# A change to a kernel

A Trainium2 kernel in Tile. Each change is traced through the code before it is run; then its result is given, and at the end why.

## The inputs

From the reference program:

~~~python
D_MODEL = 1024
BATCH = 1
SEQ = 1024
DEPTH = 1
D_MIX = D_MODEL
ATT_HEADS = 8
ATT_KV_HEADS = 2
ATT_HEAD_DIM = D_MIX // 16
ATT_WIDTH = ATT_HEADS * ATT_HEAD_DIM
ATT_KV_WIDTH = ATT_KV_HEADS * ATT_HEAD_DIM
WINDOW = 128
MLSTM_HEADS = 4
MLSTM_WIDTH = D_MIX - ATT_WIDTH
MLSTM_HEAD_DIM = MLSTM_WIDTH // MLSTM_HEADS
MLSTM_CHUNK = 64
QK_CONV_WIDTH = 4
IN_COLS = ATT_WIDTH + 2 * ATT_KV_WIDTH + 4 * MLSTM_WIDTH + 2 * MLSTM_HEADS
X_HEADS = 4
X_HEAD_DIM = D_MODEL // X_HEADS
MEM_LEN = 256
D_FF = 2816
FFN_CONV_WIDTH = 3
RMS_EPS = 1e-6
NEG_BIG = -1e30
kernel_name = 'hybrid_swa_mlstm_convffn_block'
_drawn_inputs = setup_inputs
def setup_inputs(seed: int = 0) -> dict:
    key = jax.random.key(seed)
    ks = jax.random.split(key, 22)
    f32 = jnp.float32
    def nrm(k, shape, scale):
        return jax.random.normal(k, shape, f32) * scale
    def gain(k, shape):
        return 1.0 + 0.02 * jax.random.normal(k, shape, f32)
    L = DEPTH
    f_bias = jnp.linspace(3.0, 6.0, MLSTM_HEADS, dtype=f32)
    return {
        'x': nrm(ks[0], (BATCH, SEQ, D_MODEL), 1.0),
        'mem': nrm(ks[1], (BATCH, MEM_LEN, D_MODEL), 1.0),
        'norm_mix_g': gain(ks[2], (L, D_MODEL)),
        'w_in': nrm(ks[3], (L, D_MODEL, IN_COLS), D_MODEL ** -0.5),
        'b_gate_if': jnp.concatenate(
            [nrm(ks[4], (L, MLSTM_HEADS), 0.1),
             f_bias[None] + nrm(ks[5], (L, MLSTM_HEADS), 0.1)], axis=-1),
        'conv_qk_w': nrm(ks[6], (L, QK_CONV_WIDTH, 2 * MLSTM_WIDTH), QK_CONV_WIDTH ** -0.5),
        'conv_qk_b': nrm(ks[7], (L, 2 * MLSTM_WIDTH), 0.02),
        'attn_sinks': nrm(ks[8], (L, ATT_HEADS), 0.5),
        'w_out': nrm(ks[9], (L, D_MIX, D_MODEL), D_MIX ** -0.5),
        'norm_xattn_g': gain(ks[10], (L, D_MODEL)),
        'norm_mem_g': gain(ks[11], (L, D_MODEL)),
        'wq_x': nrm(ks[12], (L, D_MODEL, X_HEADS * X_HEAD_DIM), D_MODEL ** -0.5),
        'wkv_x': nrm(ks[13], (L, D_MODEL, 2 * X_HEADS * X_HEAD_DIM), D_MODEL ** -0.5),
        'wo_x': nrm(ks[14], (L, X_HEADS * X_HEAD_DIM, D_MODEL), D_MODEL ** -0.5),
        'norm_ffn_g': gain(ks[15], (L, D_MODEL)),
        'w_up': nrm(ks[16], (L, D_MODEL, 2 * D_FF), D_MODEL ** -0.5),
        'conv_ffn_w': nrm(ks[17], (L, FFN_CONV_WIDTH, D_FF), FFN_CONV_WIDTH ** -0.5),
        'conv_ffn_b': nrm(ks[18], (L, D_FF), 0.02),
        'w_down': nrm(ks[19], (L, D_FF, D_MODEL), D_FF ** -0.5),
        'norm_final_g': gain(ks[20], (D_MODEL,)),
    }
def setup_inputs(seed=0):
    import zlib
    import numpy as np
    out = dict(_drawn_inputs(seed))
    spreads = {}
    factors = {'norm_mix_g': 7.131,
     'conv_qk_b': 42.356,
     'attn_sinks': 39.88,
     'norm_xattn_g': 8.0,
     'norm_mem_g': 8.0,
     'norm_ffn_g': 10.735,
     'conv_ffn_b': 30.078,
     'norm_final_g': 25.684}
    for name, (base, spread) in spreads.items():
        noise = np.random.default_rng([zlib.crc32(name.encode()), seed]).standard_normal(out[name].shape)
        drawn = base * np.exp(spread * noise) if base else spread * noise
        out[name] = jnp.asarray(drawn.astype(out[name].dtype))
    for name, factor in factors.items():
        out[name] = (out[name] * factor).astype(out[name].dtype)
    return out
~~~

## The kernel

This version passes the check below. Parts that the changes do not touch are left out, as marked.

~~~python
from contextlib import ExitStack
import concourse.bass as bass
import concourse.tile as tile
from concourse import mybir
from concourse.masks import make_identity
from concourse._compat import with_exitstack
F32 = mybir.dt.float32
F32R = mybir.dt.float32r
AF = mybir.ActivationFunctionType
ALU = mybir.AluOpType
AX = mybir.AxisListType
PSUM = bass.MemoryType.PSUM
DRAM = bass.MemoryType.DRAM
P = 128
S = 1024
D = 1024
KT = D // P
NB = S // P
HALF = 512
NM = 256
FF = 2816
NFF = FF // P
EPS = 1e-6
AH = 8
HD = 64
MH = 4
MD = 128
XH = 4
SLOT = 1024
WSLOT = 1024
NK = NFF // 2
PIECE = {"A11": 0, "S3": 1, "A12": 2, "A22": 3, "S1": 4, "S2": 5, "S4": 6}
class Pinned:
    on = False
    def __init__(self, tc, eng):
        self.tc, self.eng, self.last = tc, eng, None
    def __getattr__(self, name):
        f = getattr(self.eng, name)
        def call(*a, **k):
            ins = f(*a, **k)
            if Pinned.on:
                self.tc.keep_in_program_order(ins)
                self.last = ins.ins
            return ins
        return call
# ... lines 46 to 51 left out
):
    nc = tc.nc
    V, A, G, T = [Pinned(tc, e) for e in (nc.vector, nc.scalar, nc.gpsimd, nc.tensor)]
    const = ctx.enter_context(tc.tile_pool(name="const", bufs=1))
    wpool = ctx.enter_context(tc.tile_pool(name="wpool", bufs=3))
    big = ctx.enter_context(tc.tile_pool(name="big", bufs=33, reuse_waits="tile"))
    scr = ctx.enter_context(tc.tile_pool(name="scr", bufs=1, space=DRAM))
    mm = ctx.enter_context(tc.tile_pool(name="mm", bufs=3, space=PSUM))
    sm = ctx.enter_context(tc.tile_pool(name="sm", bufs=5, space=PSUM))
    def slot(name, dt=F32, pool=None):
        return (pool or big).tile([P, SLOT], dt, tag="t", name=name)
    def full(name, dt=F32, pool=None):
        return slot(name, dt, pool)[:, :S]
    def ps_mm(name):
        return mm.tile([P, HALF], F32, tag="mm", name=name)
    def ps_sm(name):
        return sm.tile([P, HALF], F32, tag="sm", name=name)
    ident = const.tile([P, P], F32, name="ident")
    make_identity(nc, ident)
    ones = const.tile([P, P], F32, name="ones")
    V.memset(ones, 1.0)
    mhalf = const.tile([P, NB], F32, name="mhalf")
    V.memset(mhalf, -0.5)
    warm = const.tile([P, 1], F32, name="warm")
    A.activation(warm, ones[:, 0:1], AF.Square)
    vec = const.tile([P, 160], F32, name="vec")
    A.dma_start(vec, vectors)
    def col(i):
        return vec[:, i:i + 1]
    G_MIX, G_X, G_MEM, G_FFN, C_QK, B_QK, C_FF, B_FF = 0, 8, 16, 24, 32, 64, 72, 138
    bgate = const.tile([P, 8], F32, name="bgate")
    sink = const.tile([P, 8], F32, name="sink")
    nsink = const.tile([P, 8], F32, name="nsink")
    def small_vectors():
        nc.sync.dma_start(bgate, b_gate_if.partition_broadcast(P).rearrange("q o n -> q (o n)"))
        nc.sync.dma_start(sink, attn_sinks.partition_broadcast(P).rearrange("q o n -> q (o n)"))
    wi = [0]
    def load_w(views, width):
        wi[0] += 1
        raw = wpool.tile([P, WSLOT], F32, tag="raw", name=f"raw{wi[0]}")
        hi = wpool.tile([P, WSLOT], F32R, tag="ws", name=f"whi{wi[0]}", bufs=6)
        lo = wpool.tile([P, WSLOT], F32R, tag="ws", name=f"wlo{wi[0]}", bufs=6)
        for fn, src in views:
# ... lines 95 to 102 left out
    def w_cols(w, c0, n, k0=0, kn=KT):
        src = w[k0 * P:(k0 + kn) * P, c0:c0 + n].rearrange("(k p) c -> p k c", p=P)
        hi, lo = load_w([(lambda t: t.rearrange("p (k c) -> p k c", k=kn), src)], kn * n)
        return [t[:, :kn * n].rearrange("p (k c) -> p k c", k=kn) for t in (hi, lo)]
    def three(ps, whi, wlo, ahi, alo, first, last, wstat=True):
        if wstat:
            T.matmul(ps, lhsT=whi, rhs=ahi, start=first, stop=False)
            T.matmul(ps, lhsT=whi, rhs=alo, start=False, stop=False)
            return T.matmul(ps, lhsT=wlo, rhs=ahi, start=False, stop=last)
        else:
            T.matmul(ps, lhsT=ahi, rhs=whi, start=first, stop=False)
            T.matmul(ps, lhsT=ahi, rhs=wlo, start=False, stop=False)
            return T.matmul(ps, lhsT=alo, rhs=whi, start=False, stop=last)
    last = [None]
    def dense_T(w, act, name, n=S, order=None, mid=None):
# ... lines 118 to 129 left out
        return res
    def split_psum(ps, hi, lo, scale=None):
        if scale is None:
            A.copy(hi, ps)
            V.tensor_tensor(lo, ps, hi.bitcast(F32), op=ALU.subtract)
        else:
            A.activation(hi, ps, AF.Copy, scale=scale)
            V.scalar_tensor_tensor(lo, ps, scale, hi.bitcast(F32), op0=ALU.mult, op1=ALU.subtract)
    def split_full(src, name, eng=V):
        hi, lo = full(name + "h", F32R), full(name + "l", F32R)
        A.copy(hi, src)
        eng.tensor_tensor(lo, src, hi.bitcast(F32), op=ALU.subtract)
        return hi, lo
    def rstd_of(dst, src):
        G.tensor_scalar(dst, src, 1.0 / D, EPS, op0=ALU.mult, op1=ALU.add)
        n = dst.shape[1]
        G.tensor_tensor(dst, dst, mhalf[:, 0:1].broadcast_to([P, n]) if n > NB else mhalf[:, :n], op=ALU.pow)
    xT_d = xT.rearrange("(k p) t -> k p t", p=P)
    x1_d = scr.tile([KT, P, S], F32, name="x1_d")
    x2_d = scr.tile([S, D], F32, name="x2_d")
    pc_d = scr.tile([NFF // 2, 7, P, HALF], F32, name="pc_d")
    gate_d = scr.tile([8, S], F32, name="gate_d")
    r1 = const.tile([P, NB], F32, name="r1")
    hT = [(full(f"hh{k}", F32R), full(f"hl{k}", F32R)) for k in range(KT)]
    ssq = const.tile([P, NB], F32, name="ssq")
    xin = [[full(f"xin{hf}_{s}").rearrange("p (q t) -> p q t", q=2) for s in range(4)] for hf in range(2)]
    vraw = [full(f"vraw{s}")[:, :784].rearrange("p (k c) -> p k c", k=2) for s in range(4)]
    def load_x(hf, s):
        nc.sync.dma_start(xin[hf][s], xT_d[2 * s:2 * s + 2, :, hf * HALF:(hf + 1) * HALF].rearrange("k p t -> p k t"))
    Pinned.on = True
# ... lines 160 to 170 left out
    for _ in range(8):
# ... lines 172 to 174 left out
    def gained(hf, k):
        sl = slice(hf * HALF, (hf + 1) * HALF)
        split_psum(xin[hf][k // 2][:, k % 2, :], hT[k][0][:, sl], hT[k][1][:, sl], col(G_MIX + k))
    def squares(hf, s):
        src = xin[hf][s].rearrange("p q t -> p (q t)")
        if s == 0:
            A.activation(sqs[hf], src, AF.Square)
        else:
            t = wpool.tile([P, WSLOT], F32, tag="raw", name=f"sq1_{hf}_{s}")
            A.activation(t, src, AF.Square)
            V.tensor_tensor(sqs[hf], sqs[hf], t, op=ALU.add)
    def root_mean(hf):
        hs = slice(hf * 4, hf * 4 + 4)
        pr = ps_sm(f"pr1_{hf}")
        for i in range(4):
            for q in range(2):
                T.matmul(pr[:, i:i + 1], lhsT=sqs[hf][:, q * HALF + i * P:q * HALF + (i + 1) * P], rhs=ones[:, 0:1],
                         start=q == 0, stop=q == 1)
        V.tensor_copy(ssq[:, hs], pr[:, 0:4])
        rstd_of(r1[:, hs], ssq[:, hs])
    def root_rows(hf):
        dg = full(f"dg1_{hf}")[:, 0:HALF]
        pr = ps_sm(f"prbc{hf}")
        for i in range(4):
            sl = slice(i * P, (i + 1) * P)
            V.tensor_scalar(dg[:, sl], ident, r1[:, hf * 4 + i:hf * 4 + i + 1], None, op0=ALU.mult)
            T.matmul(pr[:, sl], lhsT=ones, rhs=dg[:, sl], start=True, stop=True)
        V.tensor_copy(rbc[:, hf * HALF:(hf + 1) * HALF], pr)
    vparts = []
    def first_weights(s):
        hi, lo = [full(f"v{q}{s}", F32R)[:, :784].rearrange("p (k c) -> p k c", k=2) for q in ("hi", "lo")]
        A.copy(hi, vraw[s])
        V.tensor_tensor(lo, vraw[s], hi.bitcast(F32), op=ALU.subtract)
        vparts.append((hi, lo))
    vs = full("vs").rearrange("p (i c) -> p i c", c=P)
    gat = const.tile([P, NB, 36], F32, name="gat")
# ... lines 211 to 213 left out
    va_last = const.tile([P, MH, 129], F32, name="va_last")
    G.memset(va_last[:, :, 128:129], 1.0)
    def value_tile(h):
        t = slot(f"va{h}")[:, :(NB - 1) * 129].rearrange("p (c d) -> p c d", c=NB - 1)
        G.memset(t[:, :, 128:129], 1.0)
        va[h] = [t[:, c, :] for c in range(NB - 1)] + [va_last[:, h, :]]
# ... lines 220 to 222 left out
    def first_values(hf, s):
        for k in (2 * s, 2 * s + 1):
            if k == KT - 1:
                root_mean(hf)
            whi, wlo = vparts[s]
            for i in range(4):
                if k == 0:
                    pvg[hf][i] = (ps_mm if hf == 0 and i < 3 else ps_sm)(f"pvg{hf}_{i}")
                sl = slice((hf * 4 + i) * P, (hf * 4 + i + 1) * P)
                three(pvg[hf][i][:, 0:392], whi[:, k % 2, :], wlo[:, k % 2, :], hT[k][0][:, sl], hT[k][1][:, sl],
                      k == 0, k == KT - 1, wstat=False)
    def keep_values(hf):
        for j, ps in enumerate(pvg[hf]):
            i = hf * 4 + j
            for h in (0, 1):
                A.activation(va[h][i][:, 0:128], ps[:, h * P:(h + 1) * P], AF.Copy, scale=r1[:, i:i + 1])
            V.tensor_scalar(vs[:, i, :], ps[:, 256:384], r1[:, i:i + 1], None, op0=ALU.mult)
            for q in range(2):
                V.scalar_tensor_tensor(gat[:, i, 32 * q:32 * q + 4], ps[:, 384 + 4 * q:388 + 4 * q], r1[:, i:i + 1],
                                       bgate[:, 4 * q:4 * q + 4], op0=ALU.mult, op1=ALU.add)
# ... lines 243 to 259 left out
    Pinned.on = False
# ... lines 261 to 263 left out
    cat = [None] * KT
    with ExitStack() as actx:
        ap = actx.enter_context(tc.tile_pool(name="ap", bufs=1, reuse_waits="tile"))
        fg = gat[:, :, 32:36]
        e = const.tile([P, NB, 4], F32, name="e")
        V.scalar_tensor_tensor(e, fg, -1.0, fg, op0=ALU.mult, op1=ALU.max)
        A.activation(e, e, AF.Exp, scale=-1.0)
        z = const.tile([P, NB, 4], F32, name="z")
        V.tensor_scalar(z, e, 2.0, None, op0=ALU.add)
        V.reciprocal(z, z)
        V.tensor_tensor(z, z, e, op=ALU.mult)
        z2 = const.tile([P, NB, 4], F32, name="z2")
        V.tensor_tensor(z2, z, z, op=ALU.mult)
        pl = const.tile([P, NB, 4], F32, name="pl")
# ... lines 278 to 280 left out
        V.scalar_tensor_tensor(pl, pl, 1.0, z, op0=ALU.add, op1=ALU.mult)
        V.tensor_scalar(fg, fg, 0.0, None, op0=ALU.min)
        V.scalar_tensor_tensor(fg, pl, -2.0, fg, op0=ALU.mult, op1=ALU.add)
        tok = const.tile([P, NB, 36], F32, name="tok")
        def gate_rows():
# ... lines 286 to 305 left out
            mprev = const.tile([4, NB], F32, name="mprev")
# ... lines 307 to 315 left out
        def gate_columns(both):
            pg = ps_sm("pgt")
            for i in range(NB):
                T.transpose(pg[:, i * 36:(i + 1) * 36], both[:, i * P:(i + 1) * P], ident[0:36, 0:36])
            V.tensor_copy(tok.rearrange("p c h -> p (c h)"), pg[:, 0:NB * 36])
        bias8 = ap.tile([P, AH, 2 * P], F32, name="bias8")
        dist = full("dist")[:, :2 * P]
        G.iota(dist, pattern=[[-1, 2 * P]], base=P, channel_multiplier=1,
               allow_small_or_imprecise_dtypes=True)
        for h in range(AH):
            V.tensor_scalar(bias8[:, h, :], dist, -8.0 * 2.0 ** -(h + 1), None, op0=ALU.mult)
        G.affine_select(bias8, bias8, pattern=[[0, AH], [-1, 2 * P]], compare_op=ALU.is_ge,
                        fill=-8e30, base=P, channel_multiplier=1)
        G.affine_select(bias8, bias8, pattern=[[0, AH], [1, 2 * P]], compare_op=ALU.is_ge,
                        fill=-8e30, base=-1, channel_multiplier=-1)
        inv = MD ** -0.5
        for h in range(MH):
# ... lines 333 to 379 left out
            W = abc.rearrange("p (c t) -> p c t", t=P)
# ... lines 381 to 388 left out
            C = None
            for hf in range(2):
# ... lines 391 to 395 left out
                sc = ap.tile([P, HALF], F32, tag="w2", name=f"sc{h}_{hf}", bufs=8)
# ... lines 397 to 402 left out
                kt = ap.tile([P, HALF], F32, tag="w2", name=f"kt{h}_{hf}", bufs=8)
# ... lines 404 to 408 left out
                for ci in range(4):
# ... lines 410 to 416 left out
                    if c < NB - 1:
                        pu = pn[:, 256:385]
                        T.matmul(pu, lhsT=kt[:, cs], rhs=va[h][c], start=True, stop=True)
                        Cn = ap.tile([P, 129], F32, tag="C", name=f"C{h}_{c}", bufs=3)
# ... lines 421 to 425 left out
                        C = Cn
                    dn = ap.tile([P, 1], F32, tag="dn", name=f"dn{h}_{c}", bufs=4)
# ... lines 428 to 431 left out
                    ho = ap.tile([P, P], F32, tag="ho", name=f"ho{h}_{c}", bufs=3)
# ... lines 433 to 437 left out
        for ps, h0, nn in dense_T(w_cols(win, 512, P), hT, "pk"):
# ... lines 439 to 447 left out
        held, pos = None, [None]
        for j in range(4):
# ... lines 450 to 454 left out
            for ps, h0, nn in dense_T(wq, hT, f"pq{j}"):
# ... lines 456 to 458 left out
                for g in range(2):
                    gs, os = slice(g * HD, (g + 1) * HD), slice((1 - g) * HD, (2 - g) * HD)
                    A.copy(qT[g][gs, sl], t[gs])
                    V.tensor_tensor(qT[g][os, sl], t[gs], qT[g][gs, sl].bitcast(F32), op=ALU.subtract)
            if j == 2:
                for c in (4, 5):
                    cat[c] = split_full(cat[c], f"c{c}", G if c in (4, 6) else V)
            if j < 3:
                cat[j] = full(f"cat{j}")
            else:
                for c in (6, 7, 0, 1):
                    cat[c] = split_full(cat[c], f"c{c}", G if c in (4, 6) else V)
                cat[j] = full("c3h", F32R), full("c3l", F32R)
            skj = sink.rearrange("p (g j) -> p j g", g=2)[:, j, :]
            nskj = nsink.rearrange("p (g j) -> p j g", g=2)[:, j, :]
            def scores(n0, j=j, qT=qT, skj=skj, nskj=nskj):
                lows = [0 if n else P for n in (n0, n0 + 1)]
                tag = f"{j}_{n0}"
                st = ap.tile([P, 24], F32, tag="st", name=f"st{tag}", bufs=4)
# ... lines 478 to 480 left out
                for g in range(2):
                    gs = slice(g * HD, (g + 1) * HD)
                    pss = ps_sm(f"ps{tag}_{g}").rearrange("p (b c) -> p b c", b=2)
                    sg_ = ap.tile([P, HALF], F32, tag="w2", name=f"sS{tag}_{g}", bufs=8)
# ... lines 485 to 506 left out
            def values(n0, got, j=j):
# ... lines 508 to 513 left out
                for g in range(2):
                    pt = ps_sm(f"pt{tag}_{g}").rearrange("p (b k c) -> p b k c", b=2, k=2)
                    pT = ap.tile([P, HALF], F32, tag="w2", name=f"pT{tag}_{g}", bufs=8)
# ... lines 517 to 551 left out
    ep = ectx.enter_context(tc.tile_pool(name="ep", bufs=6, reuse_waits="tile"))
# ... lines 553 to 555 left out
    for i in range(2):
# ... lines 557 to 559 left out
        rm = const.tile([P, 1], F32, name=f"rm{i}")
        A.activation(sq, t, AF.Square, accum_out=rm)
        rstd_of(rm, rm)
        A.activation(t, t, AF.Copy, scale=rm)
# ... lines 564 to 570 left out
    def split_gain(src, name, gain):
        hi, lo = full(name + "h", F32R), full(name + "l", F32R)
        for h0 in range(0, S, HALF):
            sl = slice(h0, h0 + HALF)
            split_psum(src[:, sl], hi[:, sl], lo[:, sl], gain)
        return hi, lo
    def residual_in(dram, ct, name, pool=None):
        t = full(name, pool=pool)
        nc.sync.dma_start(t, dram[ct])
        return t
    def square_sum(acc, src, first):
        if first:
            A.activation(acc, src, AF.Square)
        else:
            t = full("sqt")
            w = src.shape[1]
            A.activation(t[:, :w], src, AF.Square)
            V.tensor_tensor(acc, acc, t[:, :w], op=ALU.add)
    def rstd_cols(acc, name):
        pr = ps_sm(f"pr_{name}")
        for i in range(NB):
            T.matmul(pr[:, i:i + 1], lhsT=acc[:, i * P:(i + 1) * P], rhs=ones[:, 0:1], start=True, stop=True)
        r = const.tile([P, NB], F32, name=f"r_{name}")
        V.tensor_copy(r, pr[:, 0:NB])
        rstd_of(r, r)
        return r
# ... lines 597 to 602 left out
    for ct in range(KT):
# ... lines 604 to 613 left out
        for ps, h0, nn in dense_T(w, cs_, f"py{ct}", order=order):
# ... lines 615 to 623 left out
    for ct in range(KT):
        for ps, _, nn in dense_T(w_cols(wkv, ct * P, P), hmk, f"pkx{ct}", n=NM):
            split_psum(ps, kx[ct // 4][:, ct % 4, :], kx[2 + ct // 4][:, ct % 4, :])
    vx = [full(f"vx{q}", F32R) for q in range(4)]
    for hf in range(2):
# ... lines 629 to 639 left out
    rxs = const.tile([P, NB], F32, name="rxs")
    V.tensor_scalar(rxs, rx, 1.0 / 16.0, None, op0=ALU.mult)
    nrxs = const.tile([P, NB], F32, name="nrxs")
    V.tensor_scalar(nrxs, rx, -1.0 / 16.0, None, op0=ALU.mult)
    oT = []
    held, at = None, [None]
    with tc.tile_pool(name="xp", bufs=3, reuse_waits="tile") as xp:
        for h in range(XH):
# ... lines 648 to 660 left out
            def scores(i0, h=h, qx=qx):
                tag = f"x{h}_{i0}"
                pss = ps_sm(f"ps{tag}").rearrange("p (i m) -> p i m", i=2)
                st = xp.tile([P, 8], F32, tag="st", name=f"st{tag}", bufs=4)
                mx, nm, sums, rd = [st[:, 2 * q:2 * q + 2] for q in range(4)]
                sS = xp.tile([P, 2, NM], F32, tag="sS", name=f"sS{tag}", bufs=3)
# ... lines 667 to 716 left out
    cp = ctx.enter_context(tc.tile_pool(name="cp", bufs=8, reuse_waits="tile"))
    wup, wdn = w_up[0], w_down[0]
    def pair(name, pool=None):
        return full(name, pool=pool).rearrange("p (q t) -> p q t", q=2)
    def split_block(src, name):
        t = full(name, F32R)
        hi, lo = t[:, 0:HALF], t[:, HALF:S]
        A.copy(hi, src)
        V.tensor_tensor(lo, src, hi.bitcast(F32), op=ALU.subtract)
        return hi, lo
    hidden = []
    acts = {n: [None] * 4 for n in ("B11", "B21", "B22", "T1", "T2", "T3", "T4")}
    banks = [0]
    class Up:
        def __init__(self, f):
            self.f = f
            self.w, self.out = {}, {}
            if self.second is wpool:
                self.c1 = wpool.tile([P, WSLOT], F32, tag="raw", name=f"c1_{f}")
            else:
                self.c1 = full(f"c1_{f}", pool=self.second)
            self.load(self.c1, f * P)
        def load(self, t, c0):
            nc.sync.dma_start(t.rearrange("p (k c) -> p k c", k=KT),
                              wup[:, c0:c0 + P].rearrange("(k p) c -> p k c", p=P))
        def split(self, w, act):
            t = wpool.tile([P, WSLOT], F32R, tag="ws", name=f"w{self.f}_{act}", bufs=6)
            hi, lo = t[:, 0:HALF], t[:, HALF:S]
            A.copy(hi, w)
            (G if self.f < 4 else V).tensor_tensor(lo, w, hi.bitcast(F32), op=ALU.subtract)
            self.w[act] = hi, lo
        def product(self, act):
            banks[0] += 1
            ps = (ps_mm if banks[0] % 8 < 3 else ps_sm)(f"pu{self.f}_{act}")
            hi, lo = self.w[act]
            for k in range(4):
                ks = slice(k * P, (k + 1) * P)
                three(ps, hi[:, ks], lo[:, ks], acts[act][k][0], acts[act][k][1], k == 0, k == 3)
            return ps
        def split_first(self):
            self.split(self.c1[:, 0:HALF], "B11")
            self.split(self.c1[:, HALF:S], "B21")
        def load_second(self):
            if self.second is wpool:
                self.c2 = wpool.tile([P, WSLOT], F32, tag="raw", name=f"c2_{self.f}")
            else:
                self.c2 = full(f"c2_{self.f}", pool=self.second)
            self.load(self.c2, FF + self.f * P)
        def first(self, pool):
            self.space(pool)
            self.ps = self.product("B11")
            self.keep_first()
            self.ps = self.product("B21")
            self.add_second()
        def space(self, pool):
            self.u = full(f"fu{self.f}", pool=pool)
        def keep_first(self):
            A.copy(self.u[:, HALF:S], self.ps)
        def add_second(self):
            V.tensor_tensor(self.u[:, 0:HALF], self.ps, self.u[:, HALF:S], op=ALU.add)
        def sums(self, s12, s34):
            a11, a12 = self.c1[:, 0:HALF], self.c1[:, HALF:S]
            a21, a22 = self.c2[:, 0:HALF], self.c2[:, HALF:S]
            s1, s2, s3, s4 = s12[:, 0, :], s12[:, 1, :], s34[:, 0, :], s34[:, 1, :]
            V.tensor_tensor(s1, a21, a22, op=ALU.add)
            V.tensor_tensor(s2, s1, a11, op=ALU.subtract)
            V.tensor_tensor(s4, a12, s2, op=ALU.subtract)
            V.tensor_tensor(s3, a11, a21, op=ALU.subtract)
            self.s = {"T1": s1, "T2": s2, "B22": s4, "T3": s3, "T4": a22}
        def multiply(self, act):
            if act not in self.w:
                self.split(self.s[act], act)
            self.out[act] = self.product(act)
        def combine(self, act):
            ps = self.out[act]
            if act == "T2":
                self.c = pair(f"c{self.f}", big if self.f < 2 else cp)
            c21, c22 = [self.c[:, q, :] for q in range(2)]
            if act == "T2":
                V.tensor_tensor(c21, ps, self.u[:, HALF:S], op=ALU.add)
                V.tensor_tensor(c22, self.out["T1"], c21, op=ALU.add)
            if act == "B22":
                V.tensor_tensor(self.u[:, HALF:S], ps, c22, op=ALU.add)
            if act == "T3":
                V.tensor_tensor(c22, ps, c22, op=ALU.add)
                V.tensor_tensor(c21, ps, c21, op=ALU.add)
            if act == "T4":
                V.tensor_tensor(c21, ps, c21, op=ALU.add)
                if self.f < NFF - 1:
                    self.end()
        def end(self):
            f, u = self.f, self.u
            acc = full(f"fa{f}", pool=cp)
            A.activation(acc, u, AF.Identity, scale=col(C_FF + 2 * NFF + f), bias=col(B_FF + f))
            for d in (1, 2):
                V.scalar_tensor_tensor(acc[:, d:], u[:, :S - d], col(C_FF + (2 - d) * NFF + f), acc[:, d:],
                                       op0=ALU.mult, op1=ALU.add)
            A.activation(acc, acc, AF.Silu)
            (G if self.f < 4 else V).tensor_tensor(acc, acc, self.c.rearrange("p q t -> p (q t)"), op=ALU.mult)
            hidden.append(acc)
            if f % 2:
                self.hidden_sums(f // 2, *hidden[f - 1:f + 1])
        def hidden_sums(self, kp, a, b):
            queue = nc.sync if kp < NK - 1 else G
            a1, a2, b1, b2 = a[:, 0:HALF], a[:, HALF:S], b[:, 0:HALF], b[:, HALF:S]
            t = full(f"hs{kp}", pool=cp)
            s1, s2 = t[:, 0:HALF], t[:, HALF:S]
            def keep(q, n, src):
                queue.dma_start(pc_d[kp, q:q + n].rearrange("q p c -> p q c"), src.rearrange("p (q c) -> p q c", q=n))
            keep(PIECE["A12"], 2, b)
            V.tensor_tensor(s1, a2, b2, op=ALU.add)
            V.tensor_tensor(s2, s1, a1, op=ALU.subtract)
            keep(PIECE["S1"], 2, t)
            V.tensor_tensor(a2, a1, a2, op=ALU.subtract)
            keep(PIECE["A11"], 2, a)
            V.tensor_tensor(b1, b1, s2, op=ALU.subtract)
            keep(PIECE["S4"], 1, b1)
    ups = []
    xps = [[], []]
    rbs = []
    natural = None
    def normed(hf, k, q):
        t = xps[hf][k][:, q, :]
        V.scalar_tensor_tensor(t, t, col(G_FFN + k + 4 * q), rbs[hf], op0=ALU.mult, op1=ALU.mult)
        return t
    def rms_sums(hf, sqf):
        pr = ps_sm(f"prf{hf}")
        for i in range(4):
            T.matmul(pr[:, i:i + 1], lhsT=sqf[:, i * P:(i + 1) * P], rhs=ones[:, 0:1], start=True, stop=True)
        rf = const.tile([P, 4], F32, name=f"rf{hf}")
        V.tensor_copy(rf, pr[:, 0:4])
        rstd_of(rf, rf)
        return rf
    def rms_rows(hf, rf):
        dg = full(f"dgf{hf}")
        prb = ps_sm(f"prfb{hf}")
        for i in range(4):
            sl = slice(i * P, (i + 1) * P)
            V.tensor_scalar(dg[:, sl], ident, rf[:, i:i + 1], None, op0=ALU.mult)
            T.matmul(prb[:, sl], lhsT=ones, rhs=dg[:, sl], start=True, stop=True)
        rbs.append(dg[:, HALF:S])
        V.tensor_copy(rbs[hf], prb)
    for hf in range(2):
        sl = slice(hf * HALF, (hf + 1) * HALF)
        sqf = full(f"sqf{hf}")[:, :HALF]
        for k in range(4):
            xq = pair(f"x2_{hf}_{k}", cp)
            xps[hf].append(xq)
            nc.sync.dma_start(xq, x1_d.rearrange("(q k) p t -> k p q t", q=2)[k][:, :, sl])
            st = full(f"x2s{hf}_{k}").rearrange("p (q c) -> p q c", q=2)
            for q in range(2):
                ct = k + 4 * q
                whi, wlo = w_cols(wo_x[0], ct * P, P)
                last = hf == 1 and ct == KT - 1
                if last:
                    Pinned.on = True
                    for u in ups:
                        u.split_first()
                ps = ps_mm(f"pyx{hf}_{ct}")
                for kk in range(KT):
                    mmi = three(ps, whi[:, kk, :], wlo[:, kk, :], os_[kk][0][:, sl], os_[kk][1][:, sl],
# ... lines 878 to 881 left out
                if hf == 1 and ct == 0:
                    with tc.issue_after(mmi.ins):
                        rms_rows(0, rf)
                    for q_, n in ((0, "B11"), (1, "B21")):
                        for k_ in range(4):
                            acts[n][k_] = split_block(normed(0, k_, q_), f"{n}_{k_}")
                V.tensor_tensor(xq[:, q, :], ps, xq[:, q, :], op=ALU.add)
                square_sum(sqf, xq[:, q, :], ct == 0)
                if last:
                    ups[0].space(big)
                    ups[0].split(ups[0].s["T1"], "T1")
                    ups[0].ps = ups[0].product("B11")
                def natural(hf=hf, k=k, q=q, ct=ct, sl=sl, src=xq[:, q, :], dst=st[:, q, :]):
                    pt = ps_sm(f"ptn{hf}_{k}_{q}")
                    for i in range(4):
                        T.transpose(pt[:, i * P:(i + 1) * P], src[:, i * P:(i + 1) * P], ident)
                    A.copy(dst, pt)
                    nc.sync.dma_start(x2_d[sl, ct * P:(ct + 1) * P].rearrange("(i p) c -> p i c", p=P),
                                      dst.rearrange("p (i c) -> p i c", c=P))
                if last:
                    natural()
            if hf and k == 1:
                Up.second = big
                for f in range(2):
                    ups.append(Up(f))
                    ups[f].load_second()
                    ups[f].sums(pair(f"s{f}_0"), pair(f"s{f}_1"))
                Up.second = wpool
        rf = rms_sums(hf, sqf)
    u0, u1 = ups
    u2 = Up(2)
    u2.load_second()
    ups.append(u2)
    u0.keep_first()
    u1.split(u1.s["T1"], "T1")
    u0.ps = u0.product("B21")
    rms_rows(1, rf)
    u2.split(u2.c1[:, 0:HALF], "B11")
    u2.split(u2.c1[:, HALF:S], "B21")
    u1.space(big)
    u2.space(big)
    b1, b2 = [[xps[0][k][:, q, :] for k in range(4)] for q in range(2)]
    def block(name, make, engs, between=()):
        lows = []
        for k in range(5):
            if k < 4:
                src = make(k)
                t = full(f"{name}_{k}", F32R)
                hi, lo = t[:, 0:HALF], t[:, HALF:S]
                A.copy(hi, src)
                acts[name][k] = hi, lo
                lows.append((lo, src, hi))
            if k:
                lo, src, hi = lows[k - 1]
                engs[k - 1].tensor_tensor(lo, src, hi.bitcast(F32), op=ALU.subtract)
            if k < len(between):
                between[k]()
    def less_b1(q):
        def make(k):
            V.tensor_tensor(b1[k], normed(1, k, q), b1[k], op=ALU.subtract)
            return b1[k]
        return make
    def make_t3(k):
        t = xps[1][k][:, 0, :]
        V.tensor_tensor(t, xps[1][k][:, 1, :], t, op=ALU.subtract)
        return t
    def make_t4(k):
        V.tensor_tensor(b2[k], b2[k], b1[k], op=ALU.subtract)
        return b2[k]
    def multiply(act):
        for u in (u0, u1):
            u.multiply(act)
    def combine(act):
        for u in (u0, u1):
            u.combine(act)
    def start(u, act):
        u.ps = u.product(act)
    def sides(act):
        for u in (u0, u1):
            u.split(u.s[act], act)
    start(u1, "B11")
    block("T1", less_b1(0), (V, G, V, V), (
        u0.add_second,
        lambda: (u1.keep_first(), start(u1, "B21"), start(u2, "B11")),
        lambda: u1.add_second(),
        lambda: (u2.keep_first(), start(u2, "B21")),
        lambda: sides("T2"),
    ))
    multiply("T1")
    block("T2", less_b1(1), (V, G, V, V), (
        lambda: None,
        u2.add_second,
        lambda: sides("B22"),
    ))
    multiply("T2")
    block("B22", lambda k: xps[1][k][:, 1, :], (G, V, G, V))
    block("T3", make_t3, (V, G, V, V), (lambda: sides("T3"),))
    combine("T2")
    multiply("B22")
    block("T4", make_t4, (G, V, G, V), (lambda: None, lambda: sides("T4")))
    combine("B22")
    multiply("T3")
    u2.sums(pair("s2_0", cp), pair("s2_1", cp))
    u2.split(u2.s["T1"], "T1")
    combine("T3")
    multiply("T4")
    combine("T4")
    Pinned.on = False
    def following():
        u = Up(len(ups))
        ups.append(u)
        u.split_first()
        u.load_second()
        u.first(cp)
    for f in range(2, NFF):
        if f > 2:
            ups[f].sums(pair(f"s{f}_0"), pair(f"s{f}_1"))
        for act in ("T1", "T2", "B22", "T3", "T4"):
            ups[f].multiply(act)
            if act != "T1":
                ups[f].combine(act)
        if f < NFF - 1:
            following()
    xr_ = []
    for i in range(NB):
        xr_.append(full(f"x2n{i}"))
        nc.sync.dma_start(xr_[i], x2_d[i * P:(i + 1) * P, :])
    gfb = full("gfb")
    nc.sync.dma_start(gfb, norm_final_g.partition_broadcast(P))
    cols = [slice(0, HALF), slice(HALF, S)]
    U = [pair(f"U{i}") for i in range(2)]
    U = [U[i // 2][:, i % 2, :] for i in range(4)]
    kept = {}
    def rows(kp, odd, h):
        k = 2 * kp + odd
        return wdn[k * P:(k + 1) * P, cols[h]]
    def step(name, piece, kp):
        raw = full(f"dr{name}_{kp}")
# ... lines 1020 to 1023 left out
        if name in ("P5", "P7"):
            other = wpool.tile([P, WSLOT], F32, tag="raw", name=f"do{name}_{kp}")[:, 0:HALF]
# ... lines 1026 to 1034 left out
        hi, lo = [wpool.tile([P, WSLOT], F32R, tag="ws", name=f"d{q}{name}_{kp}", bufs=6) if ring
                  else full(f"d{q}{name}_{kp}", F32R) for q in "hl"]
        A.copy(hi, raw)
        V.tensor_tensor(lo, raw, hi.bitcast(F32), op=ALU.subtract)
        return hi, lo
    def bank(name):
        banks[0] += 1
        return (ps_mm if banks[0] % 8 < 3 else ps_sm)(name)
    def along(ps, i, parts, kp):
        hi, lo = parts
        sl = slice(i * P, (i + 1) * P)
        three(ps, hi[:, HALF:S], lo[:, HALF:S], hi[:, sl], lo[:, sl], kp == 0, kp == NK - 1, wstat=False)
    todo = []
    def work(n):
        while todo and n:
            todo.pop(0)()
            n -= 1
    def multiply_all(name, piece):
        ps = [bank(f"pd{name}_{i}") for i in range(4)]
# ... lines 1054 to 1064 left out
    def later(f, *a):
        todo.append(lambda: f(*a))
    def add(i, h, src, op=ALU.add):
        x = xr_[i][:, cols[h]]
        V.tensor_tensor(x, x, src, op=op)
    ots, mss = {}, {}
    def half_done(i, h, early):
        if i not in ots:
            ots[i] = full(f"ot{i}", pool=cp), full(f"sq{i}", pool=cp)
            mss[i] = const.tile([P, 2], F32, name=f"ms{i}", tag="ms", bufs=8)
        ot, sq = ots[i]
        A.activation(sq[:, cols[h]], xr_[i][:, cols[h]], AF.Square, scale=D ** -0.5, accum_out=mss[i][:, h:h + 1])
        if early:
            G.tensor_scalar(mss[i][:, h:h + 1], mss[i][:, h:h + 1], EPS, None, op0=ALU.add)
            G.tensor_tensor(ot[:, cols[h]], xr_[i][:, cols[h]], gfb[:, cols[h]], op=ALU.mult)
    def root(i):
        ms = mss[i]
        G.tensor_tensor(ms[:, 0:1], ms[:, 1:2], ms[:, 0:1], op=ALU.add)
        G.tensor_tensor(ms[:, 0:1], ms[:, 0:1], mhalf[:, 0:1], op=ALU.pow)
    def finish(i, early):
        ot, r3 = ots[i][0], mss[i][:, 0:1]
        late = 1 - early
        V.scalar_tensor_tensor(ot[:, cols[late]], xr_[i][:, cols[late]], r3, gfb[:, cols[late]],
                               op0=ALU.mult, op1=ALU.mult)
        A.activation(ot[:, cols[early]], ot[:, cols[early]], AF.Copy, scale=r3)
        for h in (late, early):
            (A if h == early and i == NB - 1 else nc.sync).dma_start(
                out[0][i * P:(i + 1) * P, cols[h]], ot[:, cols[h]])
# ... lines 1093 to 1117 left out
    ps = [bank(f"pdP4_{i}") for i in range(4)]
# ... lines 1119 to 1124 left out
    Pinned.on = True
# ... lines 1126 to 1133 left out
    Pinned.on = False
_OUTS = [((1, 1024, 1024), 'float32')]
def kernel(**inputs):
# ... lines 1137 to 1146 left out
    first = _np.concatenate([win[:, 1792:2048], win[:, 640:768], win[:, 2816:2824]], axis=1)
# ... lines 1148 to 1157 left out
    for name, v in ins.items():
        v = _np.ascontiguousarray(v)
        arrays[f"in_{name}_dram"] = v
        args.append(nc.dram_tensor(f"in_{name}_dram", v.shape, _mybir.dt.from_np(v.dtype), kind="ExternalInput").ap())
    for i, (shape, dtype) in enumerate(_OUTS):
        dt = _mybir.dt.from_np(_np.dtype(dtype))
        args.append(nc.dram_tensor(f"out_{i}_dram", shape, dt, kind="ExternalOutput").ap())
# ... lines 1165 to 1170 left out
~~~

## The check

Each version is built for the chip and then run in the instruction-level simulator with its race detector on. The run must end, and the outputs must be finite and agree with the reference within bounds. A version can fail by a data race, a semaphore race, a deadlock, NaN or inf, wrong values, a read of memory that it has not written, or a refusal by the build. The simulator fills memory that was never written with NaN and refuses most reads of bytes that still belong to an earlier tile. Tile gives a tile its slot at its first write; tiles of one tag take their slots in the order in which the code first writes them, while other ready work may be reordered; a deadlock over slots is found when the kernel is built.

## Change 1, to the kernel above

~~~diff
--- before.py
+++ after.py
@@ -135,10 +135,10 @@
         else:
             A.activation(hi, ps, AF.Copy, scale=scale)
             V.scalar_tensor_tensor(lo, ps, scale, hi.bitcast(F32), op0=ALU.mult, op1=ALU.subtract)
-    def split_full(src, name, eng=V):
+    def split_full(src, name):
         hi, lo = full(name + "h", F32R), full(name + "l", F32R)
         A.copy(hi, src)
-        eng.tensor_tensor(lo, src, hi.bitcast(F32), op=ALU.subtract)
+        V.tensor_tensor(lo, src, hi.bitcast(F32), op=ALU.subtract)
         return hi, lo
     def rstd_of(dst, src):
         G.tensor_scalar(dst, src, 1.0 / D, EPS, op0=ALU.mult, op1=ALU.add)
@@ -462,12 +462,12 @@
                     V.tensor_tensor(qT[g][os, sl], t[gs], qT[g][gs, sl].bitcast(F32), op=ALU.subtract)
             if j == 2:
                 for c in (4, 5):
-                    cat[c] = split_full(cat[c], f"c{c}", G if c in (4, 6) else V)
+                    cat[c] = split_full(cat[c], f"c{c}")
             if j < 3:
                 cat[j] = full(f"cat{j}")
             else:
                 for c in (6, 7, 0, 1):
-                    cat[c] = split_full(cat[c], f"c{c}", G if c in (4, 6) else V)
+                    cat[c] = split_full(cat[c], f"c{c}")
                 cat[j] = full("c3h", F32R), full("c3l", F32R)
             skj = sink.rearrange("p (g j) -> p j g", g=2)[:, j, :]
             nskj = nsink.rearrange("p (g j) -> p j g", g=2)[:, j, :]
@@ -743,7 +743,7 @@
             t = wpool.tile([P, WSLOT], F32R, tag="ws", name=f"w{self.f}_{act}", bufs=6)
             hi, lo = t[:, 0:HALF], t[:, HALF:S]
             A.copy(hi, w)
-            (G if self.f < 4 else V).tensor_tensor(lo, w, hi.bitcast(F32), op=ALU.subtract)
+            V.tensor_tensor(lo, w, hi.bitcast(F32), op=ALU.subtract)
             self.w[act] = hi, lo
         def product(self, act):
             banks[0] += 1
@@ -753,27 +753,12 @@
                 ks = slice(k * P, (k + 1) * P)
                 three(ps, hi[:, ks], lo[:, ks], acts[act][k][0], acts[act][k][1], k == 0, k == 3)
             return ps
-        def split_first(self):
-            self.split(self.c1[:, 0:HALF], "B11")
-            self.split(self.c1[:, HALF:S], "B21")
         def load_second(self):
             if self.second is wpool:
                 self.c2 = wpool.tile([P, WSLOT], F32, tag="raw", name=f"c2_{self.f}")
             else:
                 self.c2 = full(f"c2_{self.f}", pool=self.second)
             self.load(self.c2, FF + self.f * P)
-        def first(self, pool):
-            self.space(pool)
-            self.ps = self.product("B11")
-            self.keep_first()
-            self.ps = self.product("B21")
-            self.add_second()
-        def space(self, pool):
-            self.u = full(f"fu{self.f}", pool=pool)
-        def keep_first(self):
-            A.copy(self.u[:, HALF:S], self.ps)
-        def add_second(self):
-            V.tensor_tensor(self.u[:, 0:HALF], self.ps, self.u[:, HALF:S], op=ALU.add)
         def sums(self, s12, s34):
             a11, a12 = self.c1[:, 0:HALF], self.c1[:, HALF:S]
             a21, a22 = self.c2[:, 0:HALF], self.c2[:, HALF:S]
@@ -782,27 +767,37 @@
             V.tensor_tensor(s2, s1, a11, op=ALU.subtract)
             V.tensor_tensor(s4, a12, s2, op=ALU.subtract)
             V.tensor_tensor(s3, a11, a21, op=ALU.subtract)
-            self.s = {"T1": s1, "T2": s2, "B22": s4, "T3": s3, "T4": a22}
-        def multiply(self, act):
+            self.s = {"B22": s4, "T3": s3, "B11": a11, "B21": a12, "T1": s1, "T2": s2, "T4": a22}
+        def ready(self, act):
             if act not in self.w:
                 self.split(self.s[act], act)
+        def multiply(self, act):
+            self.ready(act)
             self.out[act] = self.product(act)
         def combine(self, act):
             ps = self.out[act]
+            if act == "B22":
+                self.u = full(f"fu{self.f}", pool=big if self.f < 3 else cp)
+                A.copy(self.u[:, 0:HALF], ps)
+            if act == "T3":
+                self.c = pair(f"c{self.f}", big)
+                A.copy(self.c[:, 1, :], ps)
+            u12, u11, c22, c21 = self.u[:, 0:HALF], self.u[:, HALF:S], None, None
+            if act != "B22":
+                c22, c21 = [self.c[:, q, :] for q in range(2)]
+            if act == "B11":
+                A.copy(c22, ps)
+            if act == "B21":
+                V.tensor_tensor(u11, ps, c22, op=ALU.add)
             if act == "T2":
-                self.c = pair(f"c{self.f}", big if self.f < 2 else cp)
-            c21, c22 = [self.c[:, q, :] for q in range(2)]
-            if act == "T2":
-                V.tensor_tensor(c21, ps, self.u[:, HALF:S], op=ALU.add)
+                V.tensor_tensor(c22, ps, c22, op=ALU.add)
+                V.tensor_tensor(c21, c21, c22, op=ALU.add)
+                V.tensor_tensor(u12, u12, c22, op=ALU.add)
+                V.tensor_tensor(u12, self.out["T1"], u12, op=ALU.add)
                 V.tensor_tensor(c22, self.out["T1"], c21, op=ALU.add)
-            if act == "B22":
-                V.tensor_tensor(self.u[:, HALF:S], ps, c22, op=ALU.add)
-            if act == "T3":
-                V.tensor_tensor(c22, ps, c22, op=ALU.add)
-                V.tensor_tensor(c21, ps, c21, op=ALU.add)
             if act == "T4":
                 V.tensor_tensor(c21, ps, c21, op=ALU.add)
-                if self.f < NFF - 1:
+                if 2 < self.f < NFF - 1:
                     self.end()
         def end(self):
             f, u = self.f, self.u
@@ -812,7 +807,7 @@
                 V.scalar_tensor_tensor(acc[:, d:], u[:, :S - d], col(C_FF + (2 - d) * NFF + f), acc[:, d:],
                                        op0=ALU.mult, op1=ALU.add)
             A.activation(acc, acc, AF.Silu)
-            (G if self.f < 4 else V).tensor_tensor(acc, acc, self.c.rearrange("p q t -> p (q t)"), op=ALU.mult)
+            V.tensor_tensor(acc, acc, self.c.rearrange("p q t -> p (q t)"), op=ALU.mult)
             hidden.append(acc)
             if f % 2:
                 self.hidden_sums(f // 2, *hidden[f - 1:f + 1])
@@ -852,10 +847,10 @@
         prb = ps_sm(f"prfb{hf}")
         for i in range(4):
             sl = slice(i * P, (i + 1) * P)
-            V.tensor_scalar(dg[:, sl], ident, rf[:, i:i + 1], None, op0=ALU.mult)
+            A.activation(dg[:, sl], ident, AF.Copy, scale=rf[:, i:i + 1])
             T.matmul(prb[:, sl], lhsT=ones, rhs=dg[:, sl], start=True, stop=True)
         rbs.append(dg[:, HALF:S])
-        V.tensor_copy(rbs[hf], prb)
+        A.copy(rbs[hf], prb)
     for hf in range(2):
         sl = slice(hf * HALF, (hf + 1) * HALF)
         sqf = full(f"sqf{hf}")[:, :HALF]
@@ -871,7 +866,8 @@
                 if last:
                     Pinned.on = True
                     for u in ups:
-                        u.split_first()
+                        u.ready("B22")
+                        u.ready("T3")
                 ps = ps_mm(f"pyx{hf}_{ct}")
                 for kk in range(KT):
                     mmi = three(ps, whi[:, kk, :], wlo[:, kk, :], os_[kk][0][:, sl], os_[kk][1][:, sl],
@@ -882,15 +878,17 @@
                 if hf == 1 and ct == 0:
                     with tc.issue_after(mmi.ins):
                         rms_rows(0, rf)
-                    for q_, n in ((0, "B11"), (1, "B21")):
-                        for k_ in range(4):
-                            acts[n][k_] = split_block(normed(0, k_, q_), f"{n}_{k_}")
+                    for k_ in range(4):
+                        b22 = normed(0, k_, 1)
+                        acts["B22"][k_] = split_block(b22, f"B22_{k_}")
+                        if k_ % 2 == 0:
+                            t3 = pair(f"t3_{k_}")
+                        V.tensor_tensor(t3[:, k_ % 2, :], b22, normed(0, k_, 0), op=ALU.subtract)
+                        acts["T3"][k_] = split_block(t3[:, k_ % 2, :], f"T3_{k_}")
                 V.tensor_tensor(xq[:, q, :], ps, xq[:, q, :], op=ALU.add)
                 square_sum(sqf, xq[:, q, :], ct == 0)
                 if last:
-                    ups[0].space(big)
-                    ups[0].split(ups[0].s["T1"], "T1")
-                    ups[0].ps = ups[0].product("B11")
+                    ups[0].multiply("B22")
                 def natural(hf=hf, k=k, q=q, ct=ct, sl=sl, src=xq[:, q, :], dst=st[:, q, :]):
                     pt = ps_sm(f"ptn{hf}_{k}_{q}")
                     for i in range(4):
@@ -909,99 +907,92 @@
                 Up.second = wpool
         rf = rms_sums(hf, sqf)
     u0, u1 = ups
+    u0.combine("B22")
     u2 = Up(2)
     u2.load_second()
     ups.append(u2)
-    u0.keep_first()
-    u1.split(u1.s["T1"], "T1")
-    u0.ps = u0.product("B21")
+    u0.multiply("T3")
+    u2.sums(pair("s2_0"), pair("s2_1"))
+    u1.multiply("B22")
     rms_rows(1, rf)
-    u2.split(u2.c1[:, 0:HALF], "B11")
-    u2.split(u2.c1[:, HALF:S], "B21")
-    u1.space(big)
-    u2.space(big)
-    b1, b2 = [[xps[0][k][:, q, :] for k in range(4)] for q in range(2)]
-    def block(name, make, engs, between=()):
+    u0.combine("T3")
+    u1.combine("B22")
+    u1.multiply("T3")
+    u2.ready("B22")
+    u1.combine("T3")
+    u2.multiply("B22")
+    u2.ready("T3")
+    u2.combine("B22")
+    u2.multiply("T3")
+    b12, b22, b11, b21 = [[xps[hf][k][:, q, :] for k in range(4)] for hf in range(2) for q in range(2)]
+    def block(name, make, between=(), pools=(None,) * 4):
         lows = []
         for k in range(5):
             if k < 4:
                 src = make(k)
-                t = full(f"{name}_{k}", F32R)
+                t = full(f"{name}_{k}", F32R, pool=pools[k])
                 hi, lo = t[:, 0:HALF], t[:, HALF:S]
                 A.copy(hi, src)
                 acts[name][k] = hi, lo
                 lows.append((lo, src, hi))
             if k:
                 lo, src, hi = lows[k - 1]
-                engs[k - 1].tensor_tensor(lo, src, hi.bitcast(F32), op=ALU.subtract)
+                V.tensor_tensor(lo, src, hi.bitcast(F32), op=ALU.subtract)
             if k < len(between):
                 between[k]()
-    def less_b1(q):
+    def less(dst, a, b):
         def make(k):
-            V.tensor_tensor(b1[k], normed(1, k, q), b1[k], op=ALU.subtract)
-            return b1[k]
+            V.tensor_tensor(dst[k], a[k], b[k], op=ALU.subtract)
+            return dst[k]
         return make
-    def make_t3(k):
-        t = xps[1][k][:, 0, :]
-        V.tensor_tensor(t, xps[1][k][:, 1, :], t, op=ALU.subtract)
-        return t
-    def make_t4(k):
-        V.tensor_tensor(b2[k], b2[k], b1[k], op=ALU.subtract)
-        return b2[k]
-    def multiply(act):
-        for u in (u0, u1):
+    three_ups = (u0, u1, u2)
+    def ready(act):
+        return [lambda u=u: u.ready(act) for u in three_ups]
+    def all_of(act):
+        for u in three_ups:
             u.multiply(act)
-    def combine(act):
-        for u in (u0, u1):
+        for u in three_ups:
             u.combine(act)
-    def start(u, act):
-        u.ps = u.product(act)
-    def sides(act):
-        for u in (u0, u1):
-            u.split(u.s[act], act)
-    start(u1, "B11")
-    block("T1", less_b1(0), (V, G, V, V), (
-        u0.add_second,
-        lambda: (u1.keep_first(), start(u1, "B21"), start(u2, "B11")),
-        lambda: u1.add_second(),
-        lambda: (u2.keep_first(), start(u2, "B21")),
-        lambda: sides("T2"),
-    ))
-    multiply("T1")
-    block("T2", less_b1(1), (V, G, V, V), (
-        lambda: None,
-        u2.add_second,
-        lambda: sides("B22"),
-    ))
-    multiply("T2")
-    block("B22", lambda k: xps[1][k][:, 1, :], (G, V, G, V))
-    block("T3", make_t3, (V, G, V, V), (lambda: sides("T3"),))
-    combine("T2")
-    multiply("B22")
-    block("T4", make_t4, (G, V, G, V), (lambda: None, lambda: sides("T4")))
-    combine("B22")
-    multiply("T3")
-    u2.sums(pair("s2_0", cp), pair("s2_1", cp))
-    u2.split(u2.s["T1"], "T1")
-    combine("T3")
-    multiply("T4")
-    combine("T4")
+    nothing = lambda: None
+    block("B11", lambda k: normed(1, k, 0), [nothing, nothing] + ready("B11")[:2] + [lambda: u2.combine("T3")])
+    all_of("B11")
+    block("B21", lambda k: normed(1, k, 1), [nothing] + ready("B21"))
+    all_of("B21")
+    block("T1", less(b12, b12, b11), [nothing] + ready("T1"))
+    all_of("T1")
+    block("T2", less(b22, b22, b12), [nothing] + ready("T2"))
+    for u in three_ups:
+        u.multiply("T2")
+    for u in three_ups:
+        u.ready("T4")
+    block("T4", less(b21, b21, b22), pools=(None, None, cp, cp))
+    def ahead(f):
+        u = Up(f)
+        u.load_second()
+        u.sums(pair(f"s{f}_0"), pair(f"s{f}_1"))
+        ups.append(u)
+    for u in three_ups:
+        u.combine("T2")
+    for u in three_ups:
+        u.multiply("T4")
+    ahead(3)
+    for act in ("B22", "T3"):
+        ups[3].ready(act)
+    for u in three_ups:
+        u.combine("T4")
     Pinned.on = False
-    def following():
-        u = Up(len(ups))
-        ups.append(u)
-        u.split_first()
-        u.load_second()
-        u.first(cp)
-    for f in range(2, NFF):
-        if f > 2:
-            ups[f].sums(pair(f"s{f}_0"), pair(f"s{f}_1"))
-        for act in ("T1", "T2", "B22", "T3", "T4"):
+    for f in range(3, NFF):
+        for act in ("B22", "T3"):
             ups[f].multiply(act)
-            if act != "T1":
-                ups[f].combine(act)
+            ups[f].combine(act)
+        if f == 3:
+            for u in three_ups:
+                u.end()
         if f < NFF - 1:
-            following()
+            ahead(f + 1)
+        for act in ("B11", "B21", "T1", "T2", "T4"):
+            ups[f].multiply(act)
+            ups[f].combine(act)
     xr_ = []
     for i in range(NB):
         xr_.append(full(f"x2n{i}"))
~~~

### Trace

1. The hunks in order.
 - `split_full` loses `eng`. Two callers, for `c4` to `c7`, `c0` and `c1`, drop the argument. Tag "t" of `big`.
 - `Up.split` puts its subtract on V. Tag "ws" of `wpool`.
 - `split_first`, `first`, `space`, `keep_first` and `add_second` go.
 - `sums` now also names B11 and B21. `ready` is new, and `combine` is rewritten: `fu{f}` is in `big` for f < 3, else `cp`, and `c{f}` is always in `big`.
 - `end` puts its multiply on V and runs from `combine` only for 2 < f < 21.
 - `rms_rows` moves to A.
 - In the hf loop, acts B22 and T3 are built from half 0, with `t3_0` and `t3_2`. `ready` and `multiply` of B22 replace the B11 work.
 - The pinned section is rewritten for three Ups: `s2_*` moves to `big`, `T4_2` and `T4_3` go to `cp`, and `ahead(3)` is added.
 - The main loop runs f = 3..21 with the three `end()` calls inside f == 3.

2. `split_full`: are there leftover callers that pass an engine? The two printed callers are both edited. The new operands are `src` and `hi` in SBUF on V, which is legal. Closed by `cat[c] = split_full(cat[c], f"c{c}")`.

3. Algebra: does the exchange of the token halves still give the right product? `b12, b22, b11, b21` unpacks as xps (0,q0), (0,q1), (1,q0), (1,q1). Then T1 = b12-b11, T2 = b22-T1, T4 = b21-T2 and T3 = b22-b12. With P3 = S4·B22, P7 = S3·T3, P1 = A11·B11, P2 = A12·B21, P5 = S1·T1, P6 = S2·T2 and P4 = A22·T4, `combine` gives:
 - B22: u12 = P3. T3: c21 = P7. B11: c22 = P1. B21: u11 = P2+P1.
 - T2: c22 = P1+P6, c21 = P7+P1+P6, u12 = P3+P1+P6+P5, c22 = P5+P7+P1+P6.
 - T4: c21 gains P4.

 These are the Winograd outputs, with u12 in `u[:, 0:HALF]` (half 0) and c22 in `c[:, 0, :]` (half 0). The values are right.

4. Is any half normed twice, or read before it is normed? `normed(0, k_, 1)` and `normed(0, k_, 0)` each run once per k_. `normed(1, k, 0)` runs in block B11 and `normed(1, k, 1)` in block B21. T3 is taken before T1 overwrites b12. B22 is split before T2 overwrites b22. In `combine("T3")` the write to `self.c` comes first, and `self.u` exists from B22. `combine("T1")` does nothing, so the bank of `out["T1"]` stays until T2.

5. Operand legality in the new lines: `V.tensor_tensor(c22, ps, c22)` has one PSUM input, and so does `V.tensor_tensor(u12, self.out["T1"], u12)`. The PSUM page of the Trainium skill allows a VectorE instruction one PSUM tensor input. `A.copy(rbs[hf], prb)` reads PSUM from ScalarE, which is allowed. G never gets a PSUM operand.

6. PSUM slots: three T1 products stay while three T2 products are made, so six banks of 3+5. `banks[0] % 8 < 3` gives 3 mm and 5 sm in any eight consecutive products. The T4 products are emitted after `u.combine("T2")` of all three, so their banks come free from earlier instructions. No cycle here.

7. `cp` slots: eight `x2_*` tiles fill it. `T4_2` is first written after make(0) and make(1), each of which reads `b22[k]` for the last time, so `x2_0_0` and `x2_0_1` are releasable by then. `T4_2` and `T4_3` stay to f = 21, leaving six slots.

8. `big` slots: 33 of tag "t". The tiles live after the last output projection can be counted in order.
 - Acts B22 and T3: 8. `s0_*`, `s1_*`: 4. `c1_0`, `c2_0`, `c1_1`, `c2_1`: 4, because `Up.second = big` for f < 2. `s2_*`: 2.
 - `fu0..2`: 3. `c0..2`: 3. `dgf1`: 1.
 - `s0_1`, `s1_1` and `s2_1` hold only s3 and s4, so they die with `ready("T3")`: minus 3.
 - With B11 (4) and B21 (4) the total is 30.
 - After B21, `dgf1`, `c1_0` and `c1_1` die: 27. T1 makes 31.
 - T2_0 makes 32 and T2_1 makes 33. Then `ready` of u0 frees `s0_0`, so T2_2 fits. u1 frees `s1_0` for T2_3, and u2 then frees `s2_0`: 32.
 - `ready("T4")` frees `c2_0` and `c2_1`: 30. `T4_0` and `T4_1` make 32.

9. Cross-check by name at that point: acts are 7 × 4 = 28, less the two in `cp`, so 26. `fu0..2` and `c0..2` add 6. Total 32, so one slot is free. The passing code gives a calibration: 28 acts, `fu0`, `fu1`, `fu2`, `c0`, `c1` = 33, with `s2_*` in `cp`. That fits exactly.

10. What does `ahead(3)` need? `u.sums(pair(f"s{f}_0"), pair(f"s{f}_1"))` takes both pairs from `big`. The write of s1 gives `s3_0` slot 33. The write of s4, `V.tensor_tensor(s4, a12, s2, ...)`, is the first write of `s3_1` and needs a 34th.

11. Can one of the 33 be released before that write? The 26 acts are read by `ups[f].multiply(act)` up to f = 21. `s3_0` is read by the later T1 and T2 splits. `fu0..2` are read by `A.activation(acc, u, ...)` in `end()`, and `c0..2` by the multiply at its end. For f < 3 `combine("T4")` no longer calls `end()`, by `if 2 < self.f < NFF - 1`. Those calls sit in `if f == 3:` after `multiply` and `combine` of B22 and T3.

12. Could the scheduler hoist `end()` of u0 in front? Its `acc` `fa0` is in `cp`, first written after `fu3` in the same tag. `fu3` is first written by `combine("B22")` of f = 3, whose product needs the split of s4, which lives in `s3_1`. In addition, `c0` needs `u0.combine("T4")`, a pinned V instruction behind the blocked V write. So `s3_1` waits for `fu0` or a `c`, these wait for `fa0`, `fa0` for `fu3`, and `fu3` for `s3_1`: a closed cycle.

13. Remaining place: for f ≥ 4 the loop would hold 26 acts, `s_f` (2), `s_{f+1}` (2) and two `c`, 32 in all, which fits. `hidden` is appended 0, 1, 2, 3 in order. Neither place adds a fault.

14. Weighing: the arithmetic, PSUM and operand rules hold. The 34-tile demand on 33 slots at `ahead(3)` is certain on every schedule and is met when the build allocates slots, before anything runs. The forecast is a deadlock over `big` slots.

Verdict before the run: it deadlocks (chance of passing: 6 in 100).

### Result

The version deadlocked.

~~~text
DeadlockException: Deadlock detected!
Tile c2_4_7342 (needed by I-7343, InstDMACopy from kernel.py::740) is waiting for a slot of tag 'raw' of pool 'wpool' (bufs=3); all of that tag's slots are held by c1_3_7264, c1_4_7340, c2_3_7266.
Tile s3_1_7269 (needed by I-7272, InstTensorTensor from kernel.py::40) is waiting for a slot of tag 't' of pool 'big' (bufs=33); all of that tag's slots are held by B11_0_6922, B11_1_6925, B11_2_6929, B11_3_6936, B21_0_6991, B21_1_6994, B21_2_7001, B21_3_7008, B22_0_6416, B22_1_6426, B22_2_6435, B22_3_6445, T1_0_7058, T1_1_7061, T1_2_7068, T1_3_7075, T2_0_7122, T2_1_7125, T2_2_7132, T2_3_7139, T3_0_6422, T3_1_6431, T3_2_6441, T3_3_6450, T4_0_7195, T4_1_7198, c0_6868, c1_6888, c2_6943, fu0_6819, fu1_6870, fu2_6906, s3_0_7268.
If the tiles on a line above must be live at the same time, raise bufs= for their tag or give some of them another tag.
  line 1156, in kernel: with _tile.TileContext(nc) as tc:
~~~

## Trying a fix

Steps 10 to 12 found this: s3_1 is the 34th tile for the 33 listed holders in `big`, and `fu0` to `fu2` cannot leave first. The wait of `c2_4` on `raw` follows from the stalled f = 3 work. Only s3_1 needs another place; `cp` has room.

~~~diff
--- before.py
+++ after.py
@@ -970,5 +970,5 @@
         u = Up(f)
         u.load_second()
-        u.sums(pair(f"s{f}_0"), pair(f"s{f}_1"))
+        u.sums(pair(f"s{f}_0"), pair(f"s{f}_1", cp if f == 3 else None))
         ups.append(u)
     for u in three_ups:
~~~

After block T4 the eight `x2_*` tiles are dead, so `cp` holds `T4_2`, `T4_3` and six free slots; `s3_1` takes one and dies at `ready("T3")`, before `fu3`. The remaining risk is `c3`: `big` is still full at 33, so its first write waits for a holder to be released, for instance by an `end()`. That work is unpinned and needs only `cp`, so it can be scheduled first. Left-out lines after the loop add a smaller risk. Chance of passing: 80 in 100.

The patched version passed the check.

The run confirms that moving `s3_1` alone to `cp` is enough for the check; the patched version was not run on a chip. It cures the fault: with `ahead(3)` the live tiles of `big` now come to 33. It gives up one `cp` slot until `s3_1` is released and takes back no part of the change. The pass does not show whether `c3` waited as forecast. By the count, moving `s3_0` to `cp` in its place would also leave 33 tiles in `big`; that was not run.

## Why change 1 failed

The rule comes from the check's text: a tile takes its slot at its first write, and tiles of one tag keep the code's order of first writes. A full ring therefore needs a holder whose release does not depend on the waiting write. Before the change, `combine("T4")` called `end()` for Ups 0 and 1 at once, so `fu0`, `fu1`, `c0` and `c1` were on their way out before f = 3 prepared its sums; the sums of Up 2, prepared earlier, lay in `cp`.

On a chip. The build stops while the instructions are being ordered, so no program exists and nothing reaches a chip.

The trace in hindsight. Steps 8 to 12 decided it; their count and their cycle hold, and the message bears them out. Step 9's calibration also recounts: 28 + 3 + 2 = 33 in the earlier passing kernel.

Step 13 examined neither the `raw` ring that the message names nor the first write of `c3` at f = 3, which comes before the three `end()` calls while `big` is full. The patched version leaves the three `raw` buffers and the place of `c3` as they were and passes, so neither was a second fault.

To carry over. When a change puts off the last reader of one or more tiles past the preparation of the next iteration, list every live tile of that tag at the preparation's first writes and compare the sum with `bufs`. Where the sum is larger, look for a holder whose release does not depend on the waiting tile; the build deadlocks when there is none.
